# A change to a kernel

A Trainium2 kernel in Tile. Each change is traced through the code before it is run; then its result is given, and at the end why.

## The inputs

From the reference program:

~~~python
D_MODEL = 1024
BATCH = 1
SEQ = 256
DEPTH = 1
N_HEADS = 8
HEAD_DIM = D_MODEL // N_HEADS
ATTN_WIDTH = N_HEADS * HEAD_DIM
CONV_WIDTH = D_MODEL
CONV_KERNEL = 31
MOBA_BLOCK = 256
MOBA_TOPK = 3
Q_CHUNK = 64
D_FF = -(-8 * D_MODEL // (3 * 256)) * 256
EPS = 1e-6
IN_SPLITS = (CONV_WIDTH, CONV_WIDTH, ATTN_WIDTH, ATTN_WIDTH, ATTN_WIDTH, D_MODEL, D_MODEL)
IN_WIDTH = sum(IN_SPLITS)
kernel_name = 'hybrid_conformer_conv_moba_swiglu'
_first_inputs = setup_inputs
_narrow_inputs = setup_inputs
_drawn_inputs = setup_inputs
def setup_inputs(seed: int = 0) -> dict:
    key = jax.random.key(seed)
    ks = jax.random.split(key, 20)
    f32 = jnp.float32
    def nrm(k, shape, fan_in):
        return jax.random.normal(k, shape, f32) * (fan_in ** -0.5)
    def gain(k, shape):
        return 1.0 + 0.01 * jax.random.normal(k, shape, f32)
    def bias(k, shape):
        return 0.01 * jax.random.normal(k, shape, f32)
    return {
        'x': jax.random.normal(ks[0], (BATCH, SEQ, D_MODEL), f32),
        'norm1_g': gain(ks[1], (DEPTH, D_MODEL)),
        'w_in': nrm(ks[2], (DEPTH, D_MODEL, IN_WIDTH), D_MODEL),
        'dw_w': nrm(ks[3], (DEPTH, CONV_KERNEL, CONV_WIDTH), CONV_KERNEL),
        'dw_b': bias(ks[4], (DEPTH, CONV_WIDTH)),
        'conv_ln_g': gain(ks[5], (DEPTH, CONV_WIDTH)),
        'conv_ln_b': bias(ks[6], (DEPTH, CONV_WIDTH)),
        'w_conv_out': nrm(ks[7], (DEPTH, CONV_WIDTH, D_MODEL), CONV_WIDTH),
        'q_norm_g': gain(ks[8], (DEPTH, HEAD_DIM)),
        'k_norm_g': gain(ks[9], (DEPTH, HEAD_DIM)),
        'w_attn_out': nrm(ks[10], (DEPTH, ATTN_WIDTH, D_MODEL), ATTN_WIDTH),
        'w_out': nrm(ks[11], (DEPTH, D_MODEL, D_MODEL), D_MODEL),
        'norm2_g': gain(ks[12], (DEPTH, D_MODEL)),
        'w_ffn_gate': nrm(ks[13], (DEPTH, D_MODEL, D_FF), D_MODEL),
        'w_ffn_up': nrm(ks[14], (DEPTH, D_MODEL, D_FF), D_MODEL),
        'w_ffn_down': nrm(ks[15], (DEPTH, D_FF, D_MODEL), D_FF),
    }
def setup_inputs(seed=0):
    import zlib
    import numpy as np
    out = dict(_first_inputs(seed))
    spreads = {}
    factors = {'norm1_g': 8.0,
     'dw_b': 7.615,
     'conv_ln_g': 8.0,
     'conv_ln_b': 8.0,
     'q_norm_g': 8.0,
     'k_norm_g': 8.0,
     'norm2_g': 8.0}
    for name, (base, spread) in spreads.items():
        noise = np.random.default_rng([zlib.crc32(name.encode()), seed]).standard_normal(out[name].shape)
        drawn = base * np.exp(spread * noise) if base else spread * noise
        out[name] = __import__('jax').numpy.asarray(drawn.astype(out[name].dtype))
    for name, factor in factors.items():
        out[name] = (out[name] * factor).astype(out[name].dtype)
    return out
def setup_inputs(seed=0):
    out = dict(_narrow_inputs(seed))
    wider = {'dw_b': 4.81, 'conv_ln_g': 7.59, 'conv_ln_b': 7.52, 'norm2_g': 4.64}
    for name, times in wider.items():
        mean = out[name].mean()
        out[name] = (mean + times * (out[name] - mean)).astype(out[name].dtype)
    return out
def setup_inputs(seed=0):
    import zlib
    import numpy as np
    out = dict(_drawn_inputs(seed))
    spreads = {}
    factors = {}
    for name, (base, spread) in spreads.items():
        noise = np.random.default_rng([zlib.crc32(name.encode()), seed]).standard_normal(out[name].shape)
        drawn = base * np.exp(spread * noise) if base else spread * noise
        out[name] = __import__('jax').numpy.asarray(drawn.astype(out[name].dtype))
    for name, factor in factors.items():
        out[name] = (out[name] * factor).astype(out[name].dtype)
    return out
~~~

## The kernel

This version passes the check below. Lines that stand in the diff are not repeated here, as marked.

~~~python
from collections import defaultdict
from contextlib import ExitStack
import concourse.bass as bass
import concourse.tile as tile
from concourse import mybir
from concourse.masks import make_identity
from concourse._compat import with_exitstack
F32 = mybir.dt.float32
F32R = mybir.dt.float32r
BF16 = mybir.dt.bfloat16
AF = mybir.ActivationFunctionType
ALU = mybir.AluOpType
PSUM = bass.MemoryType.PSUM
P = 128
D = 1024
S = 256
T = S // P
H = 8
KC = 31
FF = 2816
KD = D // P
# ... lines 22 to 27 stand in the diff
C_DB, C_LG, C_LB, C_G2 = (KD * i for i in range(4))
# ... lines 29 to 85 stand in the diff
            at["dma"] += 1
    def on_pool(i):
        return POOL_FROM <= i < POOL_TO and i % POOL_EVERY == POOL_EVERY - 1
# ... lines 89 to 96 stand in the diff
                if i == 0:
                    split_x(part.start)
                nc.scalar.copy(hi[i][:, part, :], r[:, part, :])
                eng.tensor_sub(lo[i][:, part, :], r[:, part, :], hi[i][:, part, :].bitcast(F32))
            at["split"] += 1
    def pair(name):
        return (
# ... lines 104 to 133 stand in the diff
    nc.gpsimd.memset(mone, -1.0)
    dist = cst.tile([P, 3, P], F32, name="dist")
    for b, base in ((0, 0), (1, -P), (2, 0)):
        nc.gpsimd.iota(dist[:, b, :], pattern=[[1, P]], base=base, channel_multiplier=-1,
                       allow_small_or_imprecise_dtypes=True)
    for b in (0, 2):
        nc.gpsimd.affine_select(out=dist[:, b, :], in_=dist[:, b, :], compare_op=ALU.is_ge, fill=-BIG,
                                base=0, pattern=[[-1, P]], channel_multiplier=1)
# ... lines 142 to 183 stand in the diff
            load["turn"] += 1
            ch = live[load["turn"] % len(live)]
            conv_tap(ch)
# ... lines 187 to 231 stand in the diff
        for t in range(T):
            for j in range(2):
                nc.tensor.transpose(tr[:, t, j * P : (j + 1) * P], cacc[2 * p + j][:, t * P : (t + 1) * P], ident)
# ... lines 235 to 241 stand in the diff
            nc.vector.bn_aggr(mv[:, t, :], bst[:, t])
        rsqrt_mean(lr, mv[:, :, 1], 1, T)
        for t in range(T):
            nc.vector.tensor_scalar(yt[0][:, t, :], yt[0][:, t, :], mv[:, t, 0:1], lr[:, t : t + 1],
                                    op0=ALU.subtract, op1=ALU.mult)
    def norm_back(k2):
        if not yT:
            yT[0] = pair("y")
        yh, yl = yT[0]
        tr = bank(f"yb{k2}", 2, S)
        sl = sm.tile([P, 2, S], F32, tag="u", name=f"sl{k2}")
        for j in range(2):
            for t in range(T):
                nc.tensor.transpose(tr[:, j, t * P : (t + 1) * P],
                                    yt[0][:, t, (k2 + j) * P : (k2 + j + 1) * P], ident)
        for j in range(2):
            k = k2 + j
            nc.scalar.activation(sl[:, j, :], tr[:, j, :], AF.Silu, bias=prm[:, C_LB + k : C_LB + k + 1],
                                 scale=prm[:, C_LG + k : C_LG + k + 1])
        nc.scalar.copy(yh[:, k2 : k2 + 2, :], sl)
        nc.vector.tensor_sub(yl[:, k2 : k2 + 2, :], sl, yh[:, k2 : k2 + 2, :].bitcast(F32))
    vs = {}
    qk = {}
    def normed(name, b):
        def done(slot, acc):
            st = {}
            def squares(t):
                if t == 0:
# ... lines 270 to 283 stand in the diff
                o = qk[name, b]
                for h in range(4):
                    nc.scalar.activation(o[:, t, h * P : (h + 1) * P], acc[t][:, h * P : (h + 1) * P], AF.Copy,
                                         scale=st["m"][:, t, h : h + 1])
            late[slot + 1].append(lambda: squares(0))
            late[slot + 2].append(lambda: squares(1))
            late[slot + 2].append(root)
            late[slot + 3].append(lambda: scale(0))
            pre[slot + 4].append(lambda: scale(1))
        return done
    def v_done(b):
        def done(slot, acc):
# ... lines 296 to 306 stand in the diff
        vh = slice(h * P, (h + 1) * P)
        halves = ((0, slice(0, 1)), (1, slice(1, 3)))
        s = {}
        def turn():
            tq = bank(f"tq{h}", 4, P)
# ... lines 312 to 323 stand in the diff
            nc.tensor.matmul(s["sc"][:, 1:3, :], s["q"][:, P:], s["k"], start=True, stop=True)
            most()
        def most():
            s["nmx"] = sm.tile([P, T], F32, tag="nmx", name=f"nmx{h}")
            for t, b in halves:
                nc.vector.tensor_tensor_reduce(s["bias"][:, b, :], s["sc"][:, b, :], s["bias"][:, b, :], scale=-1.0,
# ... lines 330 to 336 stand in the diff
                                     accum_out=den[:, t : t + 1])
            nc.gpsimd.tensor_tensor(den, den, mone, op=ALU.pow)
        def divide():
            for t, b in halves:
                nc.scalar.activation(s["p"][:, b, :], s["p"][:, b, :], AF.Copy, scale=s["den"][:, t : t + 1])
        def turn_p():
# ... lines 343 to 349 stand in the diff
                aoT[0] = pair("ao")
            pv = bank(f"pv{h}", S)
            nc.tensor.matmul(pv, vs[0][:, 0, vh], s["pT"][:, 0:2, :], start=True, stop=False)
            nc.tensor.matmul(pv[:, P:], vs[0][:, 1, vh], s["pT"][:, 2, :], start=False, stop=True)
            nc.scalar.copy(aoT[0][0][:, h, :], pv)
            nc.vector.tensor_sub(aoT[0][1][:, h, :], pv, aoT[0][0][:, h, :].bitcast(F32))
        for i in (first, slot, slot + 4, slot + 5):
            busy[i] += 1
        pe_side[first] += 0.45
        pe_side[slot] += 0.65
        pe_side[slot + 4] += 0.35
        pe_side[slot + 5] += 0.65
        dve_side[slot] += 0.7
        dve_side[slot + 5] += 0.35
        jobs[first].append(turn)
        jobs[slot].append(score)
        pre[slot + 2].append(expo)
# ... lines 367 to 505 stand in the diff
    def between(i, part):
        if i == 0:
            load_x(part.start, part.stop)
            if part.stop == G:
                load_x(2, 4)
# ... lines 511 to 619 stand in the diff
    feed, args = {}, []
    for name, a in arrays.items():
# ... lines 622 to 629 stand in the diff
~~~

## The check

Each version is built for the chip and then run in the instruction-level simulator with its race detector on. The run must end, and the outputs must be finite and agree with the reference within bounds. A version can fail by a data race, a semaphore race, a deadlock, NaN or inf, wrong values, a read of memory that it has not written, or a refusal by the build. The simulator fills memory that was never written with NaN and refuses most reads of bytes that still belong to an earlier tile. Tile gives a tile its slot at its first write; tiles of one tag take their slots in the order in which the code first writes them, while other ready work may be reordered; a deadlock over slots is found when the kernel is built.

## Change 1, to the kernel above

~~~diff
--- before.py
+++ after.py
@@ -22,6 +22,7 @@
 KF = FF // P
 CW = 512
 G = 2
+U = 8
 EPS = 1e-6
 BIG = 1e30
 N_DW = KD * KC
@@ -29,57 +30,62 @@
 C_QG = 4 * KD
 C_KG = C_QG + 1
 C_DW = C_KG + 1
-N_PAR = C_DW + N_DW
+N_PAR = 384
 RAW_BUFS = 5
-POOL_FROM, POOL_TO = 12, 60
+POOL_FROM, POOL_TO = 10, 58
 POOL_EVERY = 2
-SPL_BUFS = 8
-AHEAD = 6
+SPL_BUFS = 7
+AHEAD = 5
+RAW_CONV = 3
+RAW_FF = 3
+N_FROM = 6
 HEAD_STEP = ((0, 3, 6, 9), (0, 3, 5, 7))
-SLOT = 2.6
-LOW_PART = 1.14
-TAP = 0.4
-TAP_ALONE = 0.53
+SLOT = 2.75
+LOW_PART = 1.28
+TAP = 0.39
+TAP_ALONE = 0.45
 LAG = 1.0
-REFILL = 2
 WARM = 8
 TABLE_SLOT = 57
-class Chunk:
-    def __init__(self, name, w, lhs, nk, done):
-        self.name, self.w, self.lhs, self.nk, self.done = name, w, lhs, nk, done
+class Rows:
+    def __init__(self, name, w, act, nk, done):
+        self.name, self.w, self.act, self.nk, self.done = name, w, act, nk, done
+        self.acc = None
+class Cols:
+    def __init__(self, name, w, act, nk, done):
+        self.name, self.w, self.act, self.nk, self.done = name, w, act, nk, done
         self.acc = None
 @with_exitstack
-def hybrid_block(ctx: ExitStack, tc: tile.TileContext, x, xT, par, w_in, w_co, w_ao, w_o, w_gu, w_dn, out):
+def hybrid_block(ctx: ExitStack, tc: tile.TileContext, xT, par, w_cv, w_qkv, w_g, w_co, w_ao, w_o, w_gu, w_dn, out):
     nc = tc.nc
-    cst = ctx.enter_context(tc.tile_pool(name="cst", bufs=1))
     wp = ctx.enter_context(tc.tile_pool(name="wp", bufs=1))
     t8 = ctx.enter_context(tc.tile_pool(name="t8", bufs=2))
+    cst = ctx.enter_context(tc.tile_pool(name="cst", bufs=1))
     sm = ctx.enter_context(tc.tile_pool(name="sm", bufs=2))
     ps = ctx.enter_context(tc.tile_pool(name="ps", bufs=1, space=PSUM))
     early = ctx.enter_context(ExitStack())
     ea = early.enter_context(tc.tile_pool(name="ea", bufs=1))
     ctx.enter_context(tc.manual_schedule())
     def bank(name, *shape):
-        return ps.tile([P, *shape], F32, tag="tr", bufs=2, name=name)
+        return ps.tile([P, *shape], F32, tag="tr", bufs=4, name=name)
     slots = []
     pre, jobs, post, late = (defaultdict(list) for _ in range(4))
     busy = defaultdict(int)
     pe_side, dve_side = defaultdict(float), defaultdict(float)
-    def add(*chunks):
-        n = chunks[0].nk // G
-        parts = [range(n)] if len(chunks) == 1 else [range(n // 2), range(n // 2, n)]
-        for part in parts:
-            for c in chunks:
-                slots.extend((c, g) for g in part)
+    def add(c):
+        n = c.nk // G if isinstance(c, Rows) else c.w.shape[0]
+        slots.extend((c, g) for g in range(n))
     raw, hi, lo = {}, {}, {}
     at = {"dma": 0, "split": 0}
+    def shape_of(i):
+        return (G, CW) if isinstance(slots[i][0], Rows) else (U, P)
     def parts(i):
-        return [slice(j, j + 1) for j in range(G)] if i < 3 else [slice(0, G)]
+        return [slice(j, j + 1) for j in range(G)] if i < 3 else [slice(None)]
     def stream_dma(upto):
         while at["dma"] < min(upto, len(slots)):
             i = at["dma"]
             c, g = slots[i]
-            raw[i] = wp.tile([P, G, CW], F32, tag="raw", bufs=RAW_BUFS, name=f"raw{i}")
+            raw[i] = wp.tile([P, *shape_of(i)], F32, tag="raw", bufs=RAW_BUFS, name=f"raw{i}")
             for part in parts(i):
                 nc.sync.dma_start(raw[i][:, part, :], c.w[g][:, part, :])
                 between(i, part)
@@ -89,8 +95,8 @@
     def stream_split(upto):
         while at["split"] < min(upto, len(slots)):
             i = at["split"]
-            hi[i] = wp.tile([P, G, CW], F32R, tag="whi", bufs=SPL_BUFS, name=f"whi{i}")
-            lo[i] = wp.tile([P, G, CW], F32R, tag="wlo", bufs=SPL_BUFS, name=f"wlo{i}")
+            hi[i] = wp.tile([P, *shape_of(i)], F32R, tag="whi", bufs=SPL_BUFS, name=f"whi{i}")
+            lo[i] = wp.tile([P, *shape_of(i)], F32R, tag="wlo", bufs=SPL_BUFS, name=f"wlo{i}")
             r = raw.pop(i)
             eng = nc.gpsimd if on_pool(i) else nc.vector
             for part in parts(i):
@@ -104,30 +110,41 @@
             t8.tile([P, KD, S], F32R, tag="t8h", name=name + "h"),
             t8.tile([P, KD, S], F32R, tag="t8l", name=name + "l"),
         )
-    def mm3(c, i, g, t, acc=None, cols=slice(0, CW), first=0, last=None):
-        xh, xl = c.lhs()
-        acc = c.acc[t] if acc is None else acc
-        last = c.nk - 1 if last is None else last
+    def mm_rows(c, i, g, t):
+        xh, xl = c.act()
         tok = slice(t * P, (t + 1) * P)
         for j in range(G):
             k = g * G + j
-            nc.tensor.matmul(acc, xh[:, k, tok], hi[i][:, j, cols], start=(k == first), stop=False)
-            nc.tensor.matmul(acc, xl[:, k, tok], hi[i][:, j, cols], start=False, stop=False)
-            nc.tensor.matmul(acc, xh[:, k, tok], lo[i][:, j, cols], start=False, stop=(k == last))
+            nc.tensor.matmul(c.acc[t], xh[:, k, tok], hi[i][:, j, :], start=(k == 0), stop=False)
+            nc.tensor.matmul(c.acc[t], xl[:, k, tok], hi[i][:, j, :], start=False, stop=False)
+            nc.tensor.matmul(c.acc[t], xh[:, k, tok], lo[i][:, j, :], start=False, stop=(k == c.nk - 1))
+    def mm_cols(c, i, g, units, slot):
+        xh, xl = c.act()
+        for u in units:
+            n, k = divmod(g * U + u, c.nk)
+            if k == 0:
+                c.acc = ps.tile([P, S], F32, tag="mm", bufs=4, name=f"{c.name}{n}")
+            nc.tensor.matmul(c.acc, hi[i][:, u, :], xh[:, k, :], start=(k == 0), stop=False)
+            nc.tensor.matmul(c.acc, hi[i][:, u, :], xl[:, k, :], start=False, stop=False)
+            nc.tensor.matmul(c.acc, lo[i][:, u, :], xh[:, k, :], start=False, stop=(k == c.nk - 1))
+            if k == c.nk - 1:
+                c.done(slot, n, c.acc)
     prm = cst.tile([P, N_PAR], F32, name="prm")
-    xt = ea.tile([P, KD, S + 1], F32, tag="vs", name="xt")
-    xs = cst.tile([P, T, D], F32, name="xs")
+    xt = cst.tile([P, KD, S], F32, name="xt")
+    g1 = cst.tile([P, KD], F32, name="g1")
     warm = cst.tile([P, CW], BF16, name="warm")
     nc.vector.memset(warm, 0.0)
     tiny = cst.tile([P, 1], F32, name="tiny")
     def load_table(func):
         nc.scalar.activation(tiny, warm[:, :1], func)
-    load_table(AF.Sigmoid)
+    load_table(AF.Tanh)
     wps = bank("wps", CW)
     for _ in range(WARM):
         nc.tensor.matmul(wps, warm[:, :P], warm, start=True, stop=True)
     ident = cst.tile([P, P], F32, name="ident")
     make_identity(nc, ident)
+    allone = cst.tile([P, P], F32, name="allone")
+    nc.gpsimd.memset(allone, 1.0)
     mhalf = cst.tile([P, 8], F32, name="mhalf")
     nc.gpsimd.memset(mhalf, -0.5)
     mone = cst.tile([P, T], F32, name="mone")
@@ -142,42 +159,86 @@
     def rsqrt_mean(o, ss, n, width):
         nc.gpsimd.tensor_scalar(o, ss, 1.0 / n, EPS, op0=ALU.mult, op1=ALU.add)
         nc.gpsimd.tensor_tensor(o, o, mhalf[:, :width], op=ALU.pow)
-    xg, aoT, yT, mT, hT = {}, {}, {}, {}, {}
+    xg, xn, aoT, yT, mT, hT, hn = {}, {}, {}, {}, {}, {}, {}
     rstd = cst.tile([P, T], F32, name="rstd")
-    rhalf = cst.tile([P, T], F32, name="rhalf")
-    rstd2 = cst.tile([P, T], F32, name="rstd2")
     gqs = cst.tile([P, 1], F32, name="gqs")
+    row = {}
     def r1(t):
         return rstd[:, t : t + 1]
-    cacc, ca = {}, {}
+    def row_norm(which, sq):
+        def sums():
+            ss = bank(f"ss{which}", T)
+            for t in range(T):
+                nc.tensor.matmul(ss[:, t : t + 1], sq[:, t * P : (t + 1) * P], allone[:, :1], start=True, stop=True)
+            nc.vector.tensor_scalar(rstd, ss, 1.0 / D, EPS, op0=ALU.mult, op1=ALU.add)
+            nc.gpsimd.tensor_tensor(rstd, rstd, mhalf[:, :T], op=ALU.pow)
+            row["d"] = sm.tile([P, S], F32, tag="diag", bufs=1, name=f"diag{which}")
+            for t in range(T):
+                nc.gpsimd.tensor_scalar_mul(row["d"][:, t * P : (t + 1) * P], ident, r1(t))
+        def spread():
+            rb = bank(f"rb{which}", S)
+            for t in range(T):
+                nc.tensor.matmul(rb[:, t * P : (t + 1) * P], allone, row["d"][:, t * P : (t + 1) * P],
+                                 start=True, stop=True)
+            row[which] = cst.tile([P, S], F32, tag="row", bufs=1, name=f"row{which}")
+            nc.scalar.copy(row[which], rb)
+        return sums, spread
+    def normalize(src, g, to, k2, which):
+        n = sm.tile([P, 2, S], F32, tag="u", name=f"n{which}{k2}")
+        ks = slice(k2, k2 + 2)
+        for j in range(2):
+            nc.vector.scalar_tensor_tensor(n[:, j, :], src[:, k2 + j, :], g(k2 + j), row[which],
+                                           op0=ALU.mult, op1=ALU.mult)
+        nc.scalar.copy(to[0][:, ks, :], n)
+        nc.vector.tensor_sub(to[1][:, ks, :], n, to[0][:, ks, :].bitcast(F32))
+    def g1_of(k):
+        return g1[:, k : k + 1]
+    def g2_of(k):
+        return prm[:, C_G2 + k : C_G2 + k + 1]
+    cin, cacc, th = {}, {}, {}
     yt = {}
     bst = sm.tile([P, T, 4, 6], F32, bufs=1, name="bst")
     mv = sm.tile([P, T, 2], F32, bufs=1, name="mv")
     lr = sm.tile([P, T], F32, bufs=1, name="lr")
-    chains = [{"j": None, "k": 0, "next": b} for b in range(2)]
+    chains = [{"j": None, "k": 0} for _ in range(2)]
+    ready, ended = [], set()
     load = {"pe": 0.0, "dve": 0.0, "turn": 0}
-    def clear(ch):
-        j = ch["next"]
-        cv = ch["cv"] = ps.tile([P, KC - 1 + S], F32, tag=f"cv{j % 2}", bufs=1, name=f"cv{j}")
-        nc.vector.memset(cv[:, : KC - 1], 0.0)
-    def refill(ch):
-        j, cv = ch["next"], ch["cv"]
-        for t in range(T):
-            nc.tensor.transpose(cv[:, KC - 1 + t * P : KC - 1 + (t + 1) * P],
-                                ca[j // 2][:, t, (j % 2) * P : (j % 2 + 1) * P], ident)
-        cacc[j] = ea.tile([P, S], F32, tag="cacc", bufs=4, name=f"cacc{j}")
-        ch["j"], ch["k"], ch["next"] = j, 0, j + 2
+    def conv_done(slot, n, acc):
+        j, up = divmod(n, 2)
+        scaled = j < RAW_CONV
+        def gate():
+            th[j] = sm.tile([P, S], F32, tag="e0", bufs=3, name=f"th{j}")
+            src = acc
+            if scaled:
+                src = sm.tile([P, S], F32, tag="e2", name=f"cg{j}")
+                nc.vector.tensor_mul(src, acc, row["x"])
+            nc.scalar.activation(th[j], src, AF.Tanh, scale=0.5)
+        def value():
+            src = acc
+            if scaled:
+                src = sm.tile([P, S], F32, tag="e2", name=f"cu{j}")
+                nc.vector.tensor_mul(src, acc, row["x"])
+            cin[j] = ea.tile([P, KC - 1 + S], F32, tag="cin", bufs=5, name=f"cin{j}")
+            nc.gpsimd.memset(cin[j][:, : KC - 1], 0.0)
+            nc.vector.scalar_tensor_tensor(cin[j][:, KC - 1 :], th[j], 1.0, src, op0=ALU.add, op1=ALU.mult)
+            ready.append(j)
+        (pre if not scaled else late)[slot + 1].append(value if up else gate)
+        dve_side[slot + 1] += (0.48 if up else 0.0) + (0.48 if scaled else 0.0)
     def conv_tap(ch):
         j, k = ch["j"], ch["k"]
         w = prm[:, C_DW + j * KC + k : C_DW + j * KC + k + 1]
-        src = ch["cv"][:, k : k + S]
+        src = cin[j][:, k : k + S]
         if k == 0:
+            cacc[j] = ea.tile([P, S], F32, tag="cacc", bufs=4, name=f"cacc{j}")
             nc.vector.tensor_scalar(cacc[j], src, w, prm[:, C_DB + j : C_DB + j + 1], op0=ALU.mult, op1=ALU.add)
         else:
             nc.vector.scalar_tensor_tensor(cacc[j], src, w, cacc[j], op0=ALU.mult, op1=ALU.add)
         ch["k"] += 1
     def run_taps(slot, until):
         while load["dve"] + TAP <= until:
+            for ch in chains:
+                if ch["j"] is None and ready:
+                    ch["j"], ch["k"] = ready.pop(0), 0
             live = [ch for ch in chains if ch["j"] is not None]
             if not live:
                 return
@@ -187,45 +248,20 @@
             load["dve"] += TAP if len(live) > 1 else TAP_ALONE
             if ch["k"] == KC:
                 j, ch["j"] = ch["j"], None
-                want_refill(slot, ch)
-                if j % 2:
-                    last = j == KD - 1
-                    at_ = slot + 3
+                ended.add(j)
+                if j ^ 1 in ended:
+                    last = len(ended) == KD
+                    at_ = slot + 2
                     while not last and busy[at_] > 1:
                         at_ += 1
                     busy[at_] += 1
-                    jobs[at_].append(lambda p=j // 2: norm_stats(p))
+                    jobs[at_].append(lambda p=j // 2, last=last: norm_stats(p, last))
                     pe_side[at_] += 0.45
                     dve_side[at_] += 0.7
                     if last:
                         for i in range(4):
                             (post if i % 2 else jobs)[at_ + 2 + i // 2].append(lambda i=i: norm_back(2 * i))
-    def want_refill(slot, ch):
-        j = ch["next"]
-        if j < KD and j // 2 in ca:
-            clear(ch)
-            slot += REFILL
-            post[slot].append(lambda: refill(ch))
-            pe_side[slot] += 0.25
-            dve_side[slot] += 0.1
-    def conv_done(p):
-        def done(slot, acc):
-            first = slot + (2 if p == 0 else 1)
-            def gate():
-                a = ea.tile([P, T, 256], F32, tag="ca", bufs=4, name=f"ca{p}")
-                for t in range(T):
-                    sg = sm.tile([P, 256], F32, tag="e0", name=f"csg{p}{t}")
-                    nc.scalar.activation(sg, acc[t][:, :256], AF.Sigmoid, scale=r1(t))
-                    nc.vector.scalar_tensor_tensor(a[:, t, :], acc[t][:, 256:], r1(t), sg, op0=ALU.mult, op1=ALU.mult)
-                ca[p] = a
-                for ch in chains:
-                    if ch["j"] is None and ch["next"] // 2 == p:
-                        clear(ch)
-                        (jobs[first + 2] if p == 0 else post[first]).append(lambda ch=ch: refill(ch))
-            pre[first].append(gate)
-            dve_side[first] += 0.8
-        return done
-    def norm_stats(p):
+    def norm_stats(p, last):
         if not yt:
             yt[0] = ea.tile([P, T, D], F32, tag="yt", name="yt")
         tr = bank(f"ytr{p}", T, 256)
@@ -235,7 +271,7 @@
         nc.scalar.copy(yt[0][:, :, p * 256 : (p + 1) * 256], tr)
         for t in range(T):
             nc.vector.bn_stats(bst[:, t, p, :], tr[:, t, :])
-        if p == KD // 2 - 1:
+        if last:
             norm_scale()
     def norm_scale():
         for t in range(T):
@@ -270,14 +306,12 @@
                     st["sq"] = sm.tile([P, T, 4], F32, tag="sq", name="sq")
                 sq = st["sq"]
                 for h in range(4):
-                    junk = sm.tile([P, P], F32, tag="junk", name="junk")
-                    nc.scalar.activation(junk, acc[t][:, h * P : (h + 1) * P], AF.Square, scale=r1(t),
+                    junk = ea.tile([P, P], F32, tag="junk", bufs=2, name="junk")
+                    nc.scalar.activation(junk, acc[t][:, h * P : (h + 1) * P], AF.Square,
                                          accum_out=sq[:, t, h : h + 1])
             def root():
                 m = st["m"] = sm.tile([P, T, 4], F32, tag="m", name="m")
                 rsqrt_mean(m.rearrange("p t h -> p (t h)"), st["sq"].rearrange("p t h -> p (t h)"), P, 8)
-                for t in range(T):
-                    nc.gpsimd.tensor_scalar_mul(m[:, t, :], m[:, t, :], r1(t))
             def scale(t):
                 if t == 0:
                     qk[name, b] = ea.tile([P, T, CW], F32, tag=name, name=f"{name}{b}")
@@ -296,11 +330,17 @@
             def evac(t):
                 if not vs:
                     vs[0] = ea.tile([P, T, D], F32, tag="vs", name="vs")
-                nc.scalar.activation(vs[0][:, t, b * CW : (b + 1) * CW], acc[t], AF.Copy, scale=r1(t))
-            late[slot + 1].append(lambda: evac(0))
-            late[slot + 2].append(lambda: evac(1))
+                nc.scalar.activation(vs[0][:, t, b * CW : (b + 1) * CW], acc[t], AF.Copy,
+                                     scale=1.0 if b else r1(t))
+            late[slot + 1 if b else N_FROM - 1].append(lambda: evac(0))
+            late[slot + 2 if b else N_FROM].append(lambda: evac(1))
+        return done
+    def k_done(b):
+        def done(slot, acc):
+            normed("k", b)(slot, acc)
             for i in range(4):
-                head(slot + 1 + i, slot + 2 + HEAD_STEP[b][i], 4 * b + i)
+                first = slot + 5 + i
+                head(first, first + 1 + (HEAD_STEP[b][i] - i), 4 * b + i)
         return done
     def head(first, slot, h):
         hs = slice((h % 4) * P, (h % 4 + 1) * P)
@@ -312,12 +352,12 @@
             for i, n in enumerate("qk"):
                 for t in range(T):
                     nc.tensor.transpose(tq[:, 2 * i + t, :], qk[n, h // 4][:, t, hs], ident)
-            s["q"] = sm.tile([P, S], F32, tag="qT", bufs=4, name=f"qT{h}")
-            s["k"] = sm.tile([P, S], F32, tag="kT", bufs=4, name=f"kT{h}")
+            s["q"] = ea.tile([P, S], F32, tag="qT", bufs=4, name=f"qT{h}")
+            s["k"] = ea.tile([P, S], F32, tag="kT", bufs=4, name=f"kT{h}")
             nc.scalar.activation(s["q"], tq[:, 0:2, :], AF.Copy, scale=gqs)
             nc.scalar.activation(s["k"], tq[:, 2:4, :], AF.Copy, scale=prm[:, C_KG : C_KG + 1])
         def score():
-            s["bias"] = sm.tile([P, 3, P], F32, tag="bias", name=f"bias{h}")
+            s["bias"] = ea.tile([P, 3, P], F32, tag="bias", bufs=2, name=f"bias{h}")
             nc.scalar.mul(s["bias"], dist, 2.0 ** (-8.0 * (h + 1) / H))
             s["sc"] = bank(f"sc{h}", 4, P)
             nc.tensor.matmul(s["sc"][:, 0, :], s["q"][:, :P], s["k"][:, :P], start=True, stop=True)
@@ -330,7 +370,7 @@
                                                scalar=3.0e38, op0=ALU.add, op1=ALU.min,
                                                accum_out=s["nmx"][:, t : t + 1])
         def expo():
-            p = s["p"] = sm.tile([P, 3, P], F32, tag="p", name=f"p{h}")
+            p = s["p"] = ea.tile([P, 3, P], F32, tag="p", bufs=2, name=f"p{h}")
             den = s["den"] = sm.tile([P, T], F32, tag="den", name=f"den{h}")
             for t, b in halves:
                 nc.scalar.activation(p[:, b, :], s["bias"][:, b, :], AF.Exp, bias=s["nmx"][:, t : t + 1], scale=-1.0,
@@ -343,7 +383,7 @@
             tp = bank(f"tp{h}", 4, P)
             for i in range(3):
                 nc.tensor.transpose(tp[:, i, :], s["p"][:, i, :], ident)
-            s["pT"] = sm.tile([P, 3, P], F32, tag="pT", name=f"pT{h}")
+            s["pT"] = ea.tile([P, 3, P], F32, tag="pT", bufs=2, name=f"pT{h}")
             nc.scalar.copy(s["pT"], tp[:, 0:3, :])
         def values():
             if not aoT:
@@ -367,139 +407,115 @@
         pre[slot + 3].append(divide)
         jobs[slot + 4].append(turn_p)
         jobs[slot + 5].append(values)
-    sgs = ea.tile([P, 2, T, D], F32, tag="sgs", name="sgs")
+    sgs = ea.tile([P, 2, KD, S], F32, tag="sgs", name="sgs")
     mg = sgs[:, 1]
-    def gate_done(i, b):
-        def done(slot, acc):
-            def evac():
-                for t in range(T):
-                    nc.scalar.activation(sgs[:, i, t, b * CW : (b + 1) * CW], acc[t], AF.Tanh,
-                                         scale=rhalf[:, t : t + 1])
-            pre[slot + 1].append(evac)
-        return done
-    def attn_done(b):
-        cols = slice(b * CW, (b + 1) * CW)
-        def done(slot, acc):
-            def evac():
-                for t in range(T):
-                    nc.vector.scalar_tensor_tensor(mg[:, t, cols], mg[:, t, cols], 1.0, acc[t],
-                                                   op0=ALU.add, op1=ALU.mult)
+    def gate_done(slot, n, acc):
+        i, j = divmod(n, KD)
+        pre[slot + 1].append(lambda: nc.scalar.activation(sgs[:, i, j, :], acc, AF.Tanh, scale=0.5))
+    def attn_done(slot, j, acc):
+        late[slot + 1].append(lambda: nc.vector.scalar_tensor_tensor(mg[:, j, :], mg[:, j, :], 1.0, acc,
+                                                                    op0=ALU.add, op1=ALU.mult))
+        dve_side[slot + 1] += 0.48
+    def merge_done(slot, j, acc):
+        def evac():
+            if not mT:
+                mT[0] = pair("m")
+            mh, ml = mT[0]
+            u = sm.tile([P, S], F32, tag="e1", name=f"u{j}")
+            nc.vector.scalar_tensor_tensor(u, sgs[:, 0, j, :], 1.0, acc, op0=ALU.add, op1=ALU.mult)
+            nc.vector.tensor_add(u, mg[:, j, :], u)
+            nc.scalar.activation(mh[:, j, :], u, AF.Copy, scale=0.5)
+            nc.vector.scalar_tensor_tensor(ml[:, j, :], u, 0.5, mh[:, j, :].bitcast(F32),
+                                           op0=ALU.mult, op1=ALU.subtract)
+        pre[slot + 1].append(evac)
+    s2 = cst.tile([P, S], F32, name="s2")
+    def out_done(slot, j, acc):
+        def evac():
+            if not hT:
+                hT[0] = pair("h")
+            hh, hl = hT[0]
+            nc.vector.tensor_add(xt[:, j, :], xt[:, j, :], acc)
+            nc.scalar.activation(hh[:, j, :], xt[:, j, :], AF.Copy, scale=g2_of(j))
+            nc.vector.scalar_tensor_tensor(hl[:, j, :], xt[:, j, :], g2_of(j), hh[:, j, :].bitcast(F32),
+                                           op0=ALU.mult, op1=ALU.subtract)
+        def squares():
+            sq = s2 if j == 0 else sm.tile([P, S], F32, tag="e2", name=f"hsq{j}")
+            nc.scalar.activation(sq, xt[:, j, :], AF.Square)
+            if j:
+                nc.vector.tensor_add(s2, s2, sq)
+        pre[slot + 1].append(evac)
+        pre[slot + 1].append(squares)
+        if j == KD - 1:
+            sums, spread = row_norm("h", s2)
+            post[slot + 1].append(sums)
+            post[slot + 2].append(spread)
+            hn[0] = None
+            for i in range(KD // 2):
+                late[slot + 3 + i].append(lambda i=i: norm_h(i))
+    def norm_h(i):
+        if hn[0] is None:
+            hn[0] = pair("hn")
+        normalize(xt, g2_of, hn[0], 2 * i, "h")
+    ff, fs = {}, {}
+    def ffn_done(slot, n, acc):
+        j, up = divmod(n, 2)
+        scaled = j < RAW_FF
+        def gate():
+            src = acc
+            if scaled:
+                src = sm.tile([P, S], F32, tag="e2", name=f"fg{j}")
+                nc.vector.tensor_mul(src, acc, row["h"])
+            fs[j] = sm.tile([P, S], F32, tag="e0", bufs=3, name=f"fs{j}")
+            nc.scalar.activation(fs[j], src, AF.Silu)
+        def value():
+            if not ff:
+                early.close()
+                late_pool = ctx.enter_context(tc.tile_pool(name="ff", bufs=1))
+                ff[0] = (late_pool.tile([P, KF, S], F32R, name="fh"), late_pool.tile([P, KF, S], F32R, name="fl"))
+            fh, fl = ff[0]
+            src = acc
+            if scaled:
+                src = sm.tile([P, S], F32, tag="e2", name=f"fu{j}")
+                nc.vector.tensor_mul(src, acc, row["h"])
+            f = sm.tile([P, S], F32, tag="e1", name=f"f{j}")
+            nc.vector.tensor_mul(f, src, fs[j])
+            nc.scalar.copy(fh[:, j, :], f)
+            nc.vector.tensor_sub(fl[:, j, :], f, fh[:, j, :].bitcast(F32))
+        step = 3 if scaled and j == 0 else 1
+        late[slot + step].append(value if up else gate)
+    def down_done(slot, j, acc):
+        def evac():
+            o = sm.tile([P, S], F32, tag="o", name=f"o{j}")
+            nc.vector.tensor_add(o, acc, xt[:, j, :])
+            nc.sync.dma_start(out[j * P : (j + 1) * P, :], o)
+        if slot == len(slots) - 1:
+            ends.append(evac)
+        else:
             late[slot + 1].append(evac)
-        return done
-    def merge_done(b):
-        cols = slice(b * CW, (b + 1) * CW)
-        def done(slot, acc):
-            def evac():
-                for t in range(T):
-                    u = sm.tile([P, CW], F32, tag="u", name=f"u{b}{t}")
-                    nc.vector.scalar_tensor_tensor(u, sgs[:, 0, t, cols], 1.0, acc[t], op0=ALU.add, op1=ALU.mult)
-                    nc.vector.tensor_add(mg[:, t, cols], mg[:, t, cols], u)
-            def turn():
-                if not mT:
-                    mT[0] = pair("m")
-                mh, ml = mT[0]
-                for k2 in (4 * b, 4 * b + 2):
-                    tr = bank(f"mtr{k2}", 2, S)
-                    for j in range(2):
-                        for t in range(T):
-                            nc.tensor.transpose(tr[:, j, t * P : (t + 1) * P],
-                                                mg[:, t, (k2 + j) * P : (k2 + j + 1) * P], ident)
-                    nc.scalar.activation(mh[:, k2 : k2 + 2, :], tr, AF.Copy, scale=0.5)
-                    nc.vector.scalar_tensor_tensor(ml[:, k2 : k2 + 2, :], tr, 0.5, mh[:, k2 : k2 + 2, :].bitcast(F32),
-                                                   op0=ALU.mult, op1=ALU.subtract)
-            pre[slot + 1].append(evac)
-            jobs[slot + 2].append(turn)
-        return done
-    s2 = sm.tile([P, T, 2], F32, bufs=1, name="s2")
-    def out_done(b):
-        cols = slice(b * CW, (b + 1) * CW)
-        def done(slot, acc):
-            def evac():
-                for t in range(T):
-                    nc.vector.tensor_add(xs[:, t, cols], xs[:, t, cols], acc[t])
-            def turn():
-                if not hT:
-                    hT[0] = pair("h")
-                hh, hl = hT[0]
-                for k2 in (4 * b, 4 * b + 2):
-                    tr = bank(f"htr{k2}", 2, S)
-                    for j in range(2):
-                        for t in range(T):
-                            nc.tensor.transpose(tr[:, j, t * P : (t + 1) * P],
-                                                xs[:, t, (k2 + j) * P : (k2 + j + 1) * P], ident)
-                    for j in range(2):
-                        k = k2 + j
-                        g = prm[:, C_G2 + k : C_G2 + k + 1]
-                        nc.scalar.activation(hh[:, k, :], tr[:, j, :], AF.Copy, scale=g)
-                        nc.vector.scalar_tensor_tensor(hl[:, k, :], tr[:, j, :], g, hh[:, k, :].bitcast(F32),
-                                                       op0=ALU.mult, op1=ALU.subtract)
-            def squares():
-                for t in range(T):
-                    junk = sm.tile([P, CW], F32, tag="u", name="junk2")
-                    nc.scalar.activation(junk, xs[:, t, cols], AF.Square, accum_out=s2[:, t, b : b + 1])
-                if b:
-                    nc.vector.tensor_add(rstd2, s2[:, :, 0], s2[:, :, 1])
-                    rsqrt_mean(rstd2, rstd2, D, T)
-            pre[slot + 1].append(evac)
-            jobs[slot + 2].append(turn)
-            late[slot + 2].append(squares)
-        return done
-    ff = {}
-    def ffn_done(c):
-        def done(slot, acc):
-            f = {}
-            def gate():
-                for t in range(T):
-                    r = rstd2[:, t : t + 1]
-                    sg = sm.tile([P, 256], F32, tag="e0", name=f"fs{c}{t}")
-                    nc.scalar.activation(sg, acc[t][:, :256], AF.Silu, scale=r)
-                    f[t] = sm.tile([P, 256], F32, tag="e1", name=f"f{c}{t}")
-                    nc.vector.scalar_tensor_tensor(f[t], acc[t][:, 256:], r, sg, op0=ALU.mult, op1=ALU.mult)
-            def turn():
-                if not ff:
-                    early.close()
-                    late_pool = ctx.enter_context(tc.tile_pool(name="ff", bufs=1))
-                    ff[0] = (late_pool.tile([P, KF, S], F32R, name="fh"), late_pool.tile([P, KF, S], F32R, name="fl"))
-                fh, fl = ff[0]
-                k2 = slice(2 * c, 2 * c + 2)
-                tr = bank(f"ftr{c}", 2, S)
-                for j in range(2):
-                    for t in range(T):
-                        nc.tensor.transpose(tr[:, j, t * P : (t + 1) * P], f[t][:, j * P : (j + 1) * P], ident)
-                nc.scalar.copy(fh[:, k2, :], tr)
-                nc.vector.tensor_sub(fl[:, k2, :], tr, fh[:, k2, :].bitcast(F32))
-            pre[slot + 1].append(gate)
-            jobs[slot + 2].append(turn)
-        return done
-    def store(b, t, acc, cols=slice(0, CW)):
-        to = slice(b * CW + cols.start, b * CW + cols.stop)
-        o = sm.tile([P, cols.stop - cols.start], F32, tag="u", name=f"o{b}{t}{cols.start}")
-        nc.vector.tensor_add(o, acc, xs[:, t, to])
-        nc.sync.dma_start(out[t * P : (t + 1) * P, to], o)
-    def down_done(b):
-        def done(slot, acc):
-            if b == 0:
-                late[slot + 1].append(lambda: [store(b, t, acc[t]) for t in range(T)])
-        return done
-    for p in range(KD // 2):
-        add(Chunk(f"conv{p}", w_in[p], lambda: xg[0], KD, conv_done(p)))
-    for b in range(2):
-        add(Chunk(f"q{b}", w_in[4 + b], lambda: xg[0], KD, normed("q", b)))
-        add(Chunk(f"k{b}", w_in[6 + b], lambda: xg[0], KD, normed("k", b)))
-        add(Chunk(f"v{b}", w_in[8 + b], lambda: xg[0], KD, v_done(b)))
-    for i in range(2):
-        for b in range(2):
-            add(Chunk(f"g{i}{b}", w_in[10 + 2 * i + b], lambda: xg[0], KD, gate_done(i, b)))
-    for b in range(2):
-        add(Chunk(f"ao{b}", w_ao[b], lambda: aoT[0], KD, attn_done(b)))
-    add(*(Chunk(f"co{b}", w_co[b], lambda: yT[0], KD, merge_done(b)) for b in range(2)))
-    add(*(Chunk(f"wo{b}", w_o[b], lambda: mT[0], KD, out_done(b)) for b in range(2)))
-    ffn = [Chunk(f"gu{c}", w_gu[c], lambda: hT[0], KD, ffn_done(c)) for c in range(FF // 256)]
-    add(*ffn[:2])
-    for c in ffn[2:]:
-        add(c)
-    for b in range(2):
-        add(Chunk(f"dn{b}", w_dn[b], lambda: ff[0], KF, down_done(b)))
+    ends = []
+    def by_x(early_):
+        return lambda: xg[0] if early_ else xn[0]
+    def qkv(name, b, done):
+        add(Rows(f"{name}{b}", w_qkv[2 * "qkv".index(name) + b], by_x(name == "v" and b == 0), KD, done))
+    qkv("v", 0, v_done(0))
+    conv_slot = len(slots)
+    class Conv(Cols):
+        pass
+    conv = Conv("conv", w_cv, None, KD, conv_done)
+    add(conv)
+    qkv("q", 0, normed("q", 0))
+    qkv("k", 0, k_done(0))
+    qkv("v", 1, v_done(1))
+    qkv("q", 1, normed("q", 1))
+    qkv("k", 1, k_done(1))
+    add(Cols("g", w_g, by_x(False), KD, gate_done))
+    add(Cols("ao", w_ao, lambda: aoT[0], KD, attn_done))
+    add(Cols("co", w_co, lambda: yT[0], KD, merge_done))
+    add(Cols("wo", w_o, lambda: mT[0], KD, out_done))
+    gu = Cols("gu", w_gu, None, KD, ffn_done)
+    gu_slot = len(slots)
+    add(gu)
+    add(Cols("dn", w_dn, lambda: ff[0], KF, down_done))
     xg[0] = pair("xg")
     def load_x(k0, k1):
         nc.sync.dma_start(xt[:, k0:k1, :], xT[:, k0:k1, :])
@@ -511,109 +527,112 @@
         elif i < KD // 2 - 1 and part.stop == G:
             load_x(2 * i + 2, 2 * i + 4)
     def split_x(k):
-        g = xt[:, k, S:]
-        nc.scalar.activation(xg[0][0][:, k, :], xt[:, k, :S], AF.Copy, scale=g)
-        nc.vector.scalar_tensor_tensor(xg[0][1][:, k, :], xt[:, k, :S], g, xg[0][0][:, k, :].bitcast(F32),
+        nc.scalar.activation(xg[0][0][:, k, :], xt[:, k, :], AF.Copy, scale=g1_of(k))
+        nc.vector.scalar_tensor_tensor(xg[0][1][:, k, :], xt[:, k, :], g1_of(k), xg[0][0][:, k, :].bitcast(F32),
                                        op0=ALU.mult, op1=ALU.subtract)
+    nc.scalar.dma_start(g1, par[:, N_PAR : N_PAR + KD])
     stream_dma(AHEAD)
-    sq = ea.tile([P, 2, S], F32, tag="yt", name="sq0")
+    sq1 = ea.tile([P, 2, S], F32, tag="yt", name="sq1")
     def square(q):
         if q == 0:
-            nc.scalar.activation(sq, xt[:, :2, :S], AF.Square)
+            nc.scalar.activation(sq1, xt[:, :2, :], AF.Square)
             return
         s = sm.tile([P, 2, S], F32, tag="u", name=f"xsq{q}")
-        nc.scalar.activation(s, xt[:, 2 * q : 2 * q + 2, :S], AF.Square)
-        nc.gpsimd.tensor_add(sq, sq, s)
+        nc.scalar.activation(s, xt[:, 2 * q : 2 * q + 2, :], AF.Square)
+        nc.vector.tensor_add(sq1, sq1, s)
         if q == KD // 2 - 1:
-            nc.gpsimd.tensor_add(sq[:, 0, :], sq[:, 0, :], sq[:, 1, :])
-    for i in range(6):
+            nc.vector.tensor_add(sq1[:, 0, :], sq1[:, 0, :], sq1[:, 1, :])
+    for i in range(AHEAD):
         stream_split(i + 1)
         for k in (2 * i + 2, 2 * i + 3):
             if k < KD:
                 split_x(k)
-        if i >= 2:
-            square(i - 2)
-    ones = cst.tile([P, 1], F32, name="ones")
-    nc.gpsimd.memset(ones, 1.0)
-    def first_norm():
-        ss = bank("ss", T)
-        for t in range(T):
-            nc.tensor.matmul(ss[:, t : t + 1], sq[:, 0, t * P : (t + 1) * P], ones, start=True, stop=True)
-        nc.vector.tensor_scalar(rstd, ss, 1.0 / D, EPS, op0=ALU.mult, op1=ALU.add)
-        nc.gpsimd.tensor_tensor(rstd, rstd, mhalf[:, :T], op=ALU.pow)
-        nc.gpsimd.tensor_scalar_mul(rhalf, rstd, 0.5)
+        if i >= 1:
+            square(i - 1)
+    sums, spread = row_norm("x", sq1[:, 0, :])
+    post[2].append(sums)
+    jobs[4].append(spread)
+    def norm_x(i):
+        if not xn:
+            xn[0] = pair("xn")
+        normalize(xt, g1_of, xn[0], 2 * i, "x")
+    for i in range(KD // 2):
+        late[4 + i].append(lambda i=i: norm_x(i))
+    def halve():
+        nc.gpsimd.tensor_scalar_mul(prm[:, C_DW : C_DW + N_DW], prm[:, C_DW : C_DW + N_DW], 0.5)
         nc.gpsimd.tensor_scalar_mul(gqs, prm[:, C_QG : C_QG + 1], float(P) ** -0.5)
-    post[4].append(first_norm)
-    late[0].append(lambda: nc.scalar.dma_start(prm, par))
-    late[16].append(lambda: nc.scalar.dma_start(xs, x.rearrange("(t p) d -> p t d", p=P)))
+    late[0].append(lambda: nc.scalar.dma_start(prm, par[:, :N_PAR]))
+    late[3].append(halve)
     late[TABLE_SLOT].append(lambda: load_table(AF.Silu))
     n = len(slots)
-    tail = 3
-    split_k = KF - tail * G
     for slot, (c, g) in enumerate(slots):
+        if c is conv:
+            c.act = by_x((slot - conv_slot) // 2 < RAW_CONV)
+        elif c is gu:
+            c.act = (lambda: hT[0]) if (slot - gu_slot) // 2 < RAW_FF else (lambda: hn[0])
         for job in pre.pop(slot, ()):
             job()
-        if g == 0:
+        rows = isinstance(c, Rows)
+        if rows and g == 0:
             c.acc = [ps.tile([P, CW], F32, tag="mm", bufs=4, name=f"{c.name}_{t}") for t in range(T)]
-        if slot < n - tail:
-            mm3(c, slot, g, 0)
+        if rows:
+            mm_rows(c, slot, g, 0)
+        else:
+            mm_cols(c, slot, g, range(U // 2), slot)
         stream_dma(slot + AHEAD + RAW_BUFS)
         stream_split(slot + AHEAD)
         for job in jobs.pop(slot, ()):
             job()
-        if slot < n - tail:
-            mm3(c, slot, g, 1, last=split_k - 1 if c is slots[-1][0] else None)
-            if slot == n - tail - 1:
-                nc.vector.tensor_add(xs[:, 1, D - CW :], xs[:, 1, D - CW :], c.acc[1])
-            for job in post.pop(slot, ()):
-                job()
-        elif slot == n - 1:
-            for i in range(tail):
-                mm3(c, n - tail + i, g - tail + 1 + i, 0)
-            store(1, 0, c.acc[0])
-            for part in range(2):
-                cols = slice(part * CW // 2, (part + 1) * CW // 2)
-                end = bank(f"end{part}", CW // 2)
-                for i in range(tail):
-                    mm3(c, n - tail + i, g - tail + 1 + i, 1, end, cols, first=split_k)
-                store(1, 1, end, cols)
+        if rows:
+            mm_rows(c, slot, g, 1)
+        else:
+            mm_cols(c, slot, g, range(U // 2, U), slot)
+        for job in post.pop(slot, ()):
+            job()
         load["pe"] += SLOT + pe_side.get(slot, 0.0)
-        load["dve"] = max(load["dve"], load["pe"] - SLOT) + (0.0 if on_pool(slot + AHEAD) else LOW_PART) + dve_side.get(slot, 0.0)
+        load["dve"] = (max(load["dve"], load["pe"] - SLOT) + (0.0 if on_pool(slot + AHEAD) else LOW_PART)
+                       + dve_side.get(slot, 0.0))
         for job in late.pop(slot, ()):
             job()
         run_taps(slot, load["pe"] + LAG)
-        if g == c.nk // G - 1:
+        if rows and g == c.nk // G - 1:
             c.done(slot, c.acc)
+    for job in ends:
+        job()
     assert not (pre or jobs or post or late)
 def kernel(**inputs):
     import numpy as np
     import concourse.bacc as bacc
     from concourse.bass_utils import run_bass_kernel_spmd
+    def rows(w):
+        k, n = w.shape
+        return w.reshape(k // (G * P), G, P, n // CW, CW).transpose(3, 0, 2, 1, 4)
     def cols(w):
         k, n = w.shape
-        return w.reshape(k // (G * P), G, P, n // CW, CW).transpose(3, 0, 2, 1, 4)
+        w = w.reshape(k // P, P, n // P, P).transpose(2, 0, 1, 3)
+        return w.reshape(-1, U, P, P).transpose(0, 2, 1, 3)
+    def twos(a, b):
+        k, n = a.shape
+        return np.stack([a.reshape(k, n // P, P), b.reshape(k, n // P, P)], axis=2).reshape(k, 2 * n)
     def vec(v):
         return v.reshape(-1, P).T
     i = {name: np.asarray(a) for name, a in inputs.items()}
-    x = i["x"].reshape(S, D)
-    gate, up = i["w_ffn_gate"][0], i["w_ffn_up"][0]
-    gu = np.stack([gate.reshape(D, FF // 256, 256), up.reshape(D, FF // 256, 256)], axis=2).reshape(D, 2 * FF)
     dw = i["dw_w"][0].reshape(KC, KD, P).transpose(2, 1, 0).reshape(P, N_DW)
     par = np.concatenate([vec(i[n][0]) for n in (
         "dw_b", "conv_ln_g", "conv_ln_b", "norm2_g", "q_norm_g", "k_norm_g")] + [dw], axis=1)
+    par = np.concatenate([par, np.zeros((P, N_PAR - par.shape[1]), par.dtype), vec(i["norm1_g"][0])], axis=1)
     w_in = i["w_in"][0]
-    cu, cg = (w_in[:, j * D : (j + 1) * D].reshape(D, KD // 2, 256) for j in range(2))
-    conv = np.stack([cg, cu], axis=2).reshape(D, 2 * D)
-    w_in = np.concatenate([conv, w_in[:, 2 * D :]], axis=1)
+    cu, cg, q, k, v, gc, ga = (w_in[:, j * D : (j + 1) * D] for j in range(7))
     arrays = {
-        "x": x,
-        "xT": np.concatenate([x.T, i["norm1_g"].reshape(D, 1)], axis=1).reshape(KD, P, S + 1).transpose(1, 0, 2),
+        "xT": i["x"].reshape(S, D).T.reshape(KD, P, S).transpose(1, 0, 2),
         "par": par,
-        "w_in": cols(w_in),
+        "w_cv": cols(twos(cg, cu)),
+        "w_qkv": rows(np.concatenate([q, k, v], axis=1)),
+        "w_g": cols(np.concatenate([gc, ga], axis=1)),
         "w_co": cols(i["w_conv_out"][0]),
         "w_ao": cols(i["w_attn_out"][0]),
         "w_o": cols(i["w_out"][0]),
-        "w_gu": cols(gu),
+        "w_gu": cols(twos(i["w_ffn_gate"][0], i["w_ffn_up"][0])),
         "w_dn": cols(i["w_ffn_down"][0]),
     }
     nc = bacc.Bacc("TRN2", target_bir_lowering=False, num_devices=1)
@@ -622,8 +641,8 @@
         a = np.ascontiguousarray(a)
         feed[f"in_{name}"] = a
         args.append(nc.dram_tensor(f"in_{name}", a.shape, mybir.dt.from_np(a.dtype), kind="ExternalInput").ap())
-    o = nc.dram_tensor("out_0", (S, D), F32, kind="ExternalOutput").ap()
+    o = nc.dram_tensor("out_0", (D, S), F32, kind="ExternalOutput").ap()
     with tile.TileContext(nc) as tc:
         hybrid_block(tc, *args, o)
     r = run_bass_kernel_spmd(nc, [feed], core_ids=[0])
-    return r.results[0]["out_0"].reshape(1, S, D)
+    return np.ascontiguousarray(r.results[0]["out_0"].T).reshape(1, S, D)
~~~

### Trace

1. The diff, hunk by hunk:
- Constants: U = 8, N_PAR = 384, SPL_BUFS 7, AHEAD 5, POOL 10..58, new timing numbers, HEAD_STEP unchanged.
- `bank` goes to 4 buffers; raw/whi/wlo take shape (2, 512) or (8, 128).
- `mm_cols` is new, with the weights stationary and a [P, S] accumulator in tag "mm".
- `row_norm` and `normalize` are new; xg stays raw, xn is normalised.
- Conv input moves from the PSUM tags "cv0/cv1" to SBUF tag "cin", 5 buffers of [P, 286], filled in `conv_done`.
- Chunk order becomes v0, conv, q0, k0, v1, q1, k1, g, ao, co, wo, gu, dn; heads hang on `k_done`.
- Gates, merge, output and FFN become feature-major; the host layouts follow, and the output is transposed back.

2. Slot numbers. Rows chunks take 8 / 2 = 4 slots. `cols` of (1024, 2048) gives 16·8 / 8 = 16 slots. So v0 0–3, conv 4–19, q0 20–23, k0 24–27, v1 28–31, q1 32–35, k1 36–39, g 40–55, ao 56–63, co 64–71, wo 72–79. gu has 44·8 units, hence 80–123; dn has 8·22 / 8 = 22, hence 124–145.

3. PSUM space: "tr" 4 + "mm" 4 = 8 banks, with no other PSUM tag left. That is exactly the eight of the Trainium skill's PSUM page.

4. SBUF space, in bytes per partition with small tiles padded to 32:
- cst: prm 1536, xt 8192, warm 1024, ident and allone 1024, dist 1536, row and s2 2048, six small ones 192; 15552.
- wp: 5·4096 + 14·4096 = 77824. t8: 4·8192 = 32768.
- sm: diag 1024, u 4096, e0 3072, e1, e2 and o 6144, small about 512; 14848.
- ea: cin 5760, cacc 4096, yt 8192, vs 8192, junk 1024, q/k 8192, qT/kT 8192, bias/p/pT 9216, sgs 16384; 69248.

The sum is 210240. The skill's SBUF page gives about 208 KiB, so it fits with about 2,600 to spare. The later "ff" pool is 45056, smaller than the ea it replaces.

5. Startup operands. `par[:, N_PAR : N_PAR + KD]` reads norm1_g, which the host concatenates after 384 columns; 34 + 248 = 282 columns are real. `square(i - 1)` runs for i = 1..4, so all four quarters enter sq1 before `post[2]`. `spread` at jobs[4] writes row x; its first reads are at late[4] and late[5]. xn is written at late[4..7], and `c.act` chooses it from slot 10 on. These are ordered.

6. "mm" rotation near v0. Its two accumulators are drained at late[5] and late[6] (`N_FROM - 1`, `N_FROM`). Conv slots 4 and 5 take the other two buffers; slots 6 and 7 take the two freed at late[5], v0's first and the one of conv slot 4. No cycle there.

7. Does the "cin" rotation hold? `cin[j]` is made in `value`: j=0 at late[6], 1 at late[8], 2 at late[10], 3 at pre[12], 4 at pre[14], 5 at pre[16]. With `bufs=5`, cin5 needs cin0's buffer, so all 31 taps of j=0 have to be done.

Run the pacing with `load["dve"] + TAP <= pe + LAG`, where pe = 2.75·(slot+1). `on_pool(slot + 5)` is true on even slots from 6. The side cost is 0, .48 or .96 as `conv_done` books it.
- Slot 6: dve 16.5 + .96 = 17.46, limit 20.25; one chain at .45 gives 6 taps, ending at 20.16.
- Slot 7: 21.92, limit 23; 2 taps. j0 = 8.
- Slot 8: 23.78, limit 25.75; two chains, 5 taps. The turn counter stands at 8, so j1 goes first: j0 = 10, j1 = 3.
- Slot 9: 2 taps. Slot 10: 5. Slot 11: 3. j0 = 15, j1 = 8.
- Slot 12: 6. Slot 13: 4. Slot 14: 6. Slot 15: 4, ending at 44.95. j0 = 25, j1 = 18; 43 taps in all.

So when `value` for j=5 is emitted in pre[16], six taps of j=0 have not yet been emitted.

8. Follow the cycle. `nc.gpsimd.memset(cin[j][:, : KC - 1], 0.0)` is cin5's first write and waits for cin0's release. Next, `nc.vector.scalar_tensor_tensor(cin[j][:, KC - 1 :], th[j], 1.0, src, ...)` is queued on VectorE and writes the same tile, so it too needs that buffer. The remaining taps of j=0, `nc.vector.scalar_tensor_tensor(cacc[j], src, w, cacc[j], ...)`, come from `run_taps(16, ...)` and later, on VectorE behind it.

The skill's PSUM page calls VectorE's queue strict FIFO. The taps therefore sit behind an instruction that needs their completion. A buffer wait on a separate queue can be harmless, as with the raw DMAs on sync, but here the releasing reads share the blocked queue. Only a reordering that lifts the taps ahead would break it, and the body is under `tc.manual_schedule()`, with order written out by hand in pre/jobs/post/late. This is a deadlock over slots, found at build.

9. Do the heads meet ao? `k_done(1)` runs at slot 39, so first = 44 + i and slot = 45 + HEAD_STEP: 45, 48, 50, 52. `jobs[slot + 5].append(values)` puts head 7 at jobs[57]. The ao chunk starts at slot 56, and `mm_cols` with units 4..7 there reads `xh[:, 7, :]` and `xl[:, 7, :]` of aoT. The writer of `aoT[0][0][:, 7, :]` is emitted one slot later. aoT takes the t8 buffer that xg left, so those bytes are an earlier tile's. This is a second fault, an unwritten read, but it needs an execution to be met. Head 6 at jobs[55] is in time.

10. Other t8 turns: mT at pre[65] after aoT's last read in slot 63; hT at pre[73] after yT's in 71; hn at late[82] after mT's in 79, filled by late[85] and first read in slot 86. Those close. yT needs xn's readers through slot 55 behind it and must be filled before co; its time depends on the pacing after slot 16 and was not run to the end.

11. FFN: the raw gate for j=0 waits to late[83] and its value to late[84]. row h is written at post[81], and the two accumulators are reused at slots 84 and 86. The order holds.

12. Weighing. Two faults stand. The cin rotation blocks the VectorE queue on its own later taps and shows while the schedule is built. The head-7 read in slot 56 is certain once anything runs, yet comes after the build. The remaining doubt is whether the builder would move ready taps ahead of the stalled write; then the unwritten read would be first. The forecast is a deadlock over the cin slots.

Verdict before the run: it deadlocks (chance of passing: 4 in 100).

### Result

The version deadlocked.

~~~text
DeadlockException: Deadlock detected!
Tile cin5_769 (needed by I-770, InstMemset from kernel.py::222) is waiting for a slot of tag 'cin' of pool 'ea' (bufs=5); all of that tag's slots are held by cin0_407, cin1_492, cin2_571, cin3_615, cin4_692.
Tile raw25_785 (needed by I-786, InstDMACopy from kernel.py::90) is waiting for a slot of tag 'raw' of pool 'wp' (bufs=5); all of that tag's slots are held by raw20_594, raw21_631, raw22_670, raw23_708, raw24_747.
If the tiles on a line above must be live at the same time, raise bufs= for their tag or give some of them another tag.
  line 645, in kernel: with tile.TileContext(nc) as tc:
~~~

## Trying a fix

Steps 7 and 8 found it: `cin5_769`, needed by the memset I-770, waits while `cin0_407` to `cin4_692` hold all five buffers; `bufs=5` set it off. Seven buffers supply the room. Step 9's late head 7 is mended in `HEAD_STEP`.

~~~diff
--- before.py
+++ after.py
@@ -40,5 +40,5 @@
 RAW_FF = 3
 N_FROM = 6
-HEAD_STEP = ((0, 3, 6, 9), (0, 3, 5, 7))
+HEAD_STEP = ((0, 3, 6, 9), (0, 3, 5, 6))
 SLOT = 2.75
 LOW_PART = 1.28
@@ -219,5 +219,5 @@
                 src = sm.tile([P, S], F32, tag="e2", name=f"cu{j}")
                 nc.vector.tensor_mul(src, acc, row["x"])
-            cin[j] = ea.tile([P, KC - 1 + S], F32, tag="cin", bufs=5, name=f"cin{j}")
+            cin[j] = ea.tile([P, KC - 1 + S], F32, tag="cin", bufs=7, name=f"cin{j}")
             nc.gpsimd.memset(cin[j][:, : KC - 1], 0.0)
             nc.vector.scalar_tensor_tensor(cin[j][:, KC - 1 :], th[j], 1.0, src, op0=ALU.add, op1=ALU.mult)
~~~

The last tap of j=0 falls in slot 18, so six buffers would fail at pre[18], while seven serve cin7 at pre[20]. Head 7's values move to jobs[56], ahead of units 4 to 7. All taps end in slot 52, so `norm_back` begins at jobs[56], after xn's last read in slot 55. Two more buffers cost 2304 bytes and leave about 300 of the estimate. That thin margin and faults hidden until execution are the risks; a pass is likelier than not. Chance of passing: 77 in 100.

The patched version passed the check.

The run confirms that seven `cin` buffers and the earlier head 7 suffice in the simulator; the patched version was not run on a chip. The patch cures the slot fault and keeps the change, giving up 2304 bytes per partition. Tying `value` to a finished chain is another place, but would hold the "mm" accumulators longer. No run tested the `HEAD_STEP` hunk alone, so its need rests on step 9's reading.

## Why change 1 failed

The rule that decides the case is that, where `tc.manual_schedule()` fixes the order on the engines, a read which frees a slot must not be queued behind an instruction that waits for that slot, directly or through another queue. Here the first write is the memset on GpSimd, and the VectorE write of `cin5`, ahead of the last taps of j=0, waits for the same buffer. It comes from the code, the given slot rule and the message. Before the change, each `clear` and `refill` after a chain's first ran only once that chain's earlier taps had reached `KC`, which protected its one buffer per chain.

On a chip. The build stops while the instructions are being ordered, so no program exists and nothing reaches a chip.

The trace in hindsight. Steps 7 and 8 decided it, and the recount of step 7's taps and of the SBUF sum gives the same 43 and 210240. Step 12 left open whether the builder would lift the taps ahead; the result settles that it does not.

Step 9's second fault stands in the code, but the failing version never ran that far, and the patched version moves head 7 ahead of the read. Step 10 left yT open. Carried on from slot 16, the same count ends the taps in slot 52, with or without the head-7 edit, so `norm_back` starts at jobs[56], after xn's last read in slot 55 and before co in slot 64. The passing run agrees with that for the patched version.

To carry over. When a change lets producers allocate rotating tiles on their own schedule, count how many consumer instructions are emitted before the tile that reuses a slot. Check whether any of the rest sit, on an in-order queue, behind an instruction that waits for that slot, directly or through another queue.
